# A change to a kernel

A Trainium2 kernel in raw Bass. Each change is traced through the code before it is run; then its result is given, and at the end why.

## The inputs

From the reference program:

~~~python
D_MODEL = 2048
BATCH = 1
SEQ = 512
DEPTH = 1
DEC_BATCH = 8
DEC_SEQ = 1
PAST_LEN = 256
PAGE_SIZE = 128
H_ATT = 8
DK_ATT = 64
DV_ATT = 128
H_RNN = 8
DK_RNN = 128
DV_RNN = 128
D_ATT = H_ATT * DV_ATT
D_RNN = H_RNN * DV_RNN
D_MIX = D_ATT + D_RNN
QK_ATT_W = H_ATT * 2 * DK_ATT
RNN_K_W = H_RNN * DK_RNN
IN_WIDTHS = (QK_ATT_W, QK_ATT_W, D_ATT, RNN_K_W, RNN_K_W, D_RNN, D_RNN)
D_IN = QK_ATT_W * 2 + D_ATT + RNN_K_W * 2 + D_RNN * 2
D_FF = 5632
CONV_W = 3
D_PLE = 256
ROPE_THETA = 10000.0
EPS = 1e-6
Q_BLOCK = 128
RNN_CHUNK = 16
NEG_INF = -1e30
kernel_name = "hymba_diffattn_hgrn2_convffn_step"
~~~

The reference program's inputs, by name, type and shape:

~~~text
x_prompt: float32 [1, 512, 2048]
x_sample: float32 [8, 1, 2048]
p_prompt: float32 [1, 1, 512, 256]
p_sample: float32 [1, 8, 1, 256]
cache_k: float32 [1, 20, 128, 8, 128]
cache_v: float32 [1, 20, 128, 8, 128]
state_rnn: float32 [1, 8, 8, 128, 128]
state_ffn_conv: float32 [1, 8, 2, 5632]
page_table: int32 [8, 2]
norm_mix: float32 [1, 2048]
w_in: float32 [1, 2048, 7168]
q_norm: float32 [1, 64]
k_norm: float32 [1, 64]
lam_q1: float32 [1, 64]
lam_k1: float32 [1, 64]
lam_q2: float32 [1, 64]
lam_k2: float32 [1, 64]
att_out_norm: float32 [1, 128]
rnn_out_norm: float32 [1, 128]
lower_bounds: float32 [2, 1024]
w_out: float32 [1, 2048, 2048]
norm_ffn: float32 [1, 2048]
w_gate: float32 [1, 2048, 5632]
w_up: float32 [1, 2048, 5632]
conv_w: float32 [1, 3, 5632]
conv_b: float32 [1, 5632]
w_down: float32 [1, 5632, 2048]
norm_ple: float32 [1, 2048]
w_ple_gate: float32 [1, 2048, 2048]
w_ple_proj: float32 [1, 256, 2048]
~~~

## The kernel

This version passes the check below. Parts that the changes do not touch are left out, as marked.

~~~python
from contextlib import ExitStack
import numpy as np
import concourse.bass as bass
from concourse import mybir
F32 = mybir.dt.float32
F32R = mybir.dt.float32r
I32 = mybir.dt.int32
ALU = mybir.AluOpType
ACT = mybir.ActivationFunctionType
AX = mybir.AxisListType
P = 128
D = 2048
SEQ = 512
NS = 8
T = SEQ + NS
TH = T // 2
TA = 256
TB = T - TA
HI_AT = TA
HALVES_T = ((0, TA), (TA, T))
LO_AT = ((0, TA), (TA + T, 2 * T))
KT = D // P
# ... lines 23 to 29 left out
FB = D_FF // P
GROUPS = 4
GF = FB // GROUPS
PAIRS_F = (GF + 1) // 2
# ... lines 34 to 42 left out
KC = 8
# ... lines 44 to 53 left out
PRODUCTS = 7
# ... lines 55 to 58 left out
C_FFN = C_OUT + OUT_CHUNKS
C_DOWN = C_FFN + PRODUCTS * FB
C_PLE = C_DOWN + GROUPS * DOWN_CHUNKS
C_END = C_PLE + PLE_CHUNKS
L_FFN = C_FFN // 2
L_DOWN = L_FFN + FB
L_PLE = L_DOWN + GROUPS * DOWN_CHUNKS // 2
# ... lines 66 to 68 left out
U_RING = 4
# ... lines 70 to 111 left out
    def task(self, name, it=0):
# ... lines 113 to 168 left out
def program(nc, a, o):
# ... lines 170 to 173 left out
    def sb(name, shape, dt=F32, into=ctx):
        return into.enter_context(nc.sbuf_tensor(name, shape, dt))
    mix_d = nc.dram_tensor("mix_scratch", [KT, P, T], F32, kind="Internal").ap()
    q_d = nc.dram_tensor("q_scratch", [HEADS, NS * P], F32, kind="Internal").ap()
    xt_d = nc.dram_tensor("x_scratch", [KT, P, T], F32, kind="Internal").ap()
    u_d = nc.dram_tensor("u_scratch", [FB, P, T], F32, kind="Internal").ap()
# ... lines 180 to 190 left out
    act_hi, act_lo = act2[:, :, HI_AT:HI_AT + T], [act2[:, :, a:b] for a, b in LO_AT]
# ... lines 192 to 203 left out
    x_nat = sb("x_nat", [P, 4, D], into=early)
    xs_nat = sb("xs_nat", [NS, D], into=early)
    xT0 = sb("xT0", [P, KT, T], into=early)
    rows_a = sb("rows_a", [P, P], into=early)
    rows_b = sb("rows_b", [P, 2, P], into=early)
# ... lines 209 to 285 left out
    xT = lt("xT", [P, KT, T])
# ... lines 287 to 291 left out
    xT_flat = xT[:, :, :].rearrange("p k t -> p (k t)")
# ... lines 293 to 308 left out
    ffs = xT[:, 7, :]
    p1_copy, u2_copy, p5_copy = [xT[:, 4 + i, TH:T] for i in range(3)]
    conv_new = xT_flat[0:10, 0:GF * P]
    conv_old = xT_flat[:, GF * P:GF * P + 4 * PAIRS_F * NS].rearrange("p (f b w) -> p f b w", b=NS, w=2)
    u_sets = [x_sets_flat[:, 0:GF * 2 * T].rearrange("p (k t) -> p k t", k=GF),
              act2_flat[:, 0:GF * 2 * T].rearrange("p (k t) -> p k t", k=GF)]
    u_raw = w_more_flat[:, 0:U_RING * T].rearrange("p (r t) -> p r t", r=U_RING)
    ffz = w_more_flat[:, U_RING * T:(U_RING + 1) * T]
    U_END = GF * 2 * T
    pT2 = act2_flat[:, U_END:U_END + 4 * T].rearrange("p (k t) -> p k t", k=2)
    pT_hi, pT_lo = pT2[:, :, HI_AT:HI_AT + T], [pT2[:, :, a:b] for a, b in LO_AT]
    act_ple = x_sets_flat[:, :].rearrange("p (k t) -> p k t", k=KT)
    ple_hi, ple_lo = act_ple[:, :, HI_AT:HI_AT + T], [act_ple[:, :, a:b] for a, b in LO_AT]
    p_nat = x_cols_flat[:, 0:5 * PLE].rearrange("p (j c) -> p j c", j=5)
    gate = x_cols_flat[:, 0:T]
    y_t = x_cols_flat[:, T:3 * T].rearrange("p (x t) -> p x t", x=2)
    y_nat = w_more_flat[:, 0:10 * P].rearrange("p (x j c) -> p x j c", x=2, j=5)
    late.close()
# ... lines 327 to 332 stand in the diff
        return M[b][:, 0, 0:2 * NS].rearrange("p (a c) -> p a c", a=2)
    def flat_sets(a, b):
        return x_cols_flat[:, a * TH:b * TH]
    X_BANK = [G[i][:, 0, 0:TH] for i in range(2)]
    Y_BANK, Z_BANK = G[0][:, 1, 0:TH], G[1][:, 1, 0:TH]
    w_landed = [sem(f"w_landed{i}") for i in range(2)]
    w_hi_ready, w_lo_ready, w_used = sem("w_hi_ready"), sem("w_lo_ready"), sem("w_used")
    g_free = [sem(f"product{i}_free") for i in range(2)]
    g_low = [sem(f"product{i}_low_read") for i in range(2)]
    g_sum = [sem(f"product{i}_summed") for i in range(2)]
# ... lines 343 to 345 left out
    def flag(name):
        if name not in S:
            S[name] = sem(name)
        return S[name]
# ... lines 350 to 366 left out
    g_out = [HEADS * 4, HEADS * 3]
    g_rnn = [x + KT // 2 for x in g_out]
    g_ffn = [x + KT // 2 for x in g_rnn]
    g_per_group = KT // 2
    g_ple = [x + GROUPS * g_per_group for x in g_ffn]
    def prep(b, j):
        return C_FFN + PRODUCTS * b + j
    def copy_step(f, i):
        return i + 1 if f == 0 else 5 * f - 1 + 2 * i
    def gate_step(f, i):
# ... lines 377 to 383 stand in the diff
        visit("early", None)
        scratch.close(1)
        for plan, (h0, h1) in zip(plans, spans):
            names = [n for slot in plan for n in slot]
            scratch.place(names)
            visit("heads", (plan, h0, h1))
            scratch.close(h1 - h0)
        scratch.place(["ss_out"])
        visit("out", None)
        scratch.close(1)
# ... lines 394 to 411 left out
    def read(name, it):
        b, v = scratch.task(name, it)
        return free[b], v
    block = ctx.enter_context(nc.Block())
    @block.sync
    def _(sp):
# ... lines 418 to 424 left out
        def load(c, slot, w, k0, n, col):
            src = w[:, bass.ds(k0, n), bass.ds(col, P)]
# ... lines 427 to 429 left out
            sp.dma_start(w_raw[:, slot, 0:n, :], src).then_inc(w_landed[slot], 16)
# ... lines 431 to 434 left out
            if f > 0:
                sp.wait_ge(w_lo_ready, prep(f - 1, (4, 5)[i]) + 1)
            sp.dma_start(raw_up[i], w_up[:, i * KC:(i + 1) * KC, f * P:(f + 1) * P]).then_inc(flag(f"up_in{i}"), 16)
        def down_weights(n):
            g, tile, j = n // DOWN_CHUNKS, n % DOWN_CHUNKS // 2, n % 2
            k0, size = ((0, 6), (6, 5))[j]
            load(C_DOWN + n, j, w_down, g * GF + k0, size, down_tile(g, tile) * P)
        def conv_rows(g):
            rows = a["state_ffn_conv"][0].rearrange("b w f -> (b w) f")
            for i in range(GF):
# ... lines 445 to 454 stand in the diff
        def setup():
            sp.dma_start(const[:, :], a["consts"][:, 0:NKEPT]).then_inc(flag("const_in"), 16)
            sp.dma_start(xs_rows[:, :], a["x_sample"].rearrange("b t (k p) -> (b t k) p", p=P)).then_inc(flag("xs_rows_in"), 16)
# ... lines 458 to 464 stand in the diff
            sp.dma_start(tables[:, :], a["consts"][:, NKEPT:]).then_inc(flag("tables_in"), 16)
            for n, name in enumerate(("lam_q1", "lam_k1", "lam_q2", "lam_k2")):
                sp.dma_start(lamv[:, n, :], a[name].to_broadcast([P, DK])).then_inc(flag("lam_in"), 16)
            sp.dma_start(pages_sb[:, :], a["page_table"].rearrange("b n -> (b n)").rearrange("(o n) -> o n", o=1)).then_inc(flag("pages_in"), 16)
            early_weights(2)
            early_weights(3)
            sp.wait_ge(flag("pages_in"), 16)
        def weights(h, s):
            if s % 2 == 0:
                j = s // 2
                name = BLOCKS[j // 2]
                load(h * HEAD_CHUNKS + j, j % 2, w_in, (j % 2) * KC, KC, h * P + BLOCK_AT[name])
        def x_back(k):
            if k not in MIX_DIRECT:
                sp.wait_ge(flag("act_lo_ready"), KT + k + 1)
            sp.dma_start(xT[:, k, :], xt_d[k]).then_inc(flag(f"tile_in{k}"), 16)
        def mix_back(k):
            sp.dma_start(xT[:, k, :], mix_d[MIX_ORDER[k]]).then_inc(flag(f"tile_in{k}"), 16)
# ... lines 483 to 523 left out
        def visit(what, arg):
# ... lines 525 to 571 left out
            elif what == "ffn":
                def u_store(f):
                    sp.wait_ge(flag("combined"), U_MADE + STEPS_C * f)
                    sp.dma_start(u_d[f], u_out).then_inc(flag("u_stored"), 16)
                for f in range(FB):
# ... lines 577 to 579 left out
                    else:
                        down_weights(0)
                    if f > 0:
                        u_store(f - 1)
                    if f + 1 < FB:
                        load_up(f + 1, 1)
                        load_gate(f + 1, 1)
                    else:
                        down_weights(1)
                    if f % GF == 0 and f + GF < FB:
                        sp.wait_ge(full[0], scratch.task("c_old", f // GF)[1])
# ... lines 591 to 608 stand in the diff
                        if g == 0 and n == 4:
                            sp.wait_ge(flag("u_stored"), FB * 16)
# ... lines 611 to 618 stand in the diff
                            sp.dma_start(p_nat[0:NS, 4, :], a["p_sample"][0, :, 0, :]).then_inc(flag("p_in"), 16)
                        for j in range(2):
                            if g > 0 or n > 1:
                                down_weights(g * DOWN_CHUNKS + 2 * n + j)
                        if g + 1 < GROUPS and 2 <= n < 2 + GF:
                            u_load((g + 1) * GF + n - 2)
            elif what == "ple":
                with sp.Fori(0, KT // 2) as m:
                    for j in range(6):
                        c, col = m * 6 + (C_PLE + j), m * (2 * P) + (j // 3) * P
# ... lines 629 to 639 left out
    def _(pe):
# ... lines 641 to 645 left out
        def task(name, it, waits=(), counts=(), reads=()):
# ... lines 647 to 650 left out
            if others:
                last = [x for x in reads if scratch.at[x] == (1 - b, max(others))][0]
                pe.wait_ge(*read(last, it))
# ... lines 654 to 668 left out
        def small(name, it, h, r):
# ... lines 670 to 678 left out
            elif name in ("v_nat", "k_nat", "i_nat"):
                if name == "v_nat":
                    b = task(name, it, [], [evacuated("v", h)])
                    src = z_v
                elif name == "k_nat":
                    b = task(name, it, [("k_rot_done", n)])
                    src = k_rot
                else:
                    b = task(name, it, [("r_k_done", m)], [evacuated("i", r)])
                    src = z_i
                for j in range(4):
                    turn(M[b][:, 0, j * P:(j + 1) * P], src[:, j * P:(j + 1) * P], P)
                if name == "i_nat":
                    for x, part_ in ((0, src), (1, r_k)):
# ... lines 693 to 695 left out
                else:
                    mm = turn(M[b][0:NS, 1, 0:P], src[:, SEQ:T], P)
# ... lines 698 to 853 left out
        def passes(out, slot, j0, k0, n, first, last, x, wait_k=None, wait_last=None):
            both, near, far = out[:, 0, :], out[:, 0, TA:2 * TA], out[:, 1, 0:TB]
            mm = None
            for j in range(n):
# ... lines 858 to 861 left out
                hi, lo = w_hi[:, slot, j0 + j, :], w_lo[:, slot, j0 + j, :]
                k = k0 + j
                begin, end = first and j == 0, last and j == n - 1
                pe.matmul(both, hi, x[:, k, 0:2 * TA], start=begin, stop=False)
                pe.matmul(far, hi, x[:, k, 2 * TA:TA + T], start=begin, stop=False)
                pe.matmul(far, hi, x[:, k, TA + T:2 * T], start=False, stop=False)
# ... lines 868 to 879 left out
                mm.then_inc(w_used, 1)
                k += n
                if after is not None and j == 0:
                    after()
        sum_task = None
        def visit(what, arg):
            nonlocal sum_task
            if what == "early":
                pe.wait_ge(flag("const_in"), 16)
                pe.wait_ge(flag("xs_rows_in"), 16)
# ... lines 890 to 901 stand in the diff
                turn(M[b][:, 0, 0:NROWS_A], rows_a[0:NROWS_A, :], NROWS_A).then_inc(full[b], 1)
                b = task("rows_b", 0)
# ... lines 904 to 911 stand in the diff
                    x_turn(t, 1)
                sum_task = scratch.task("ssx", 0)
            elif what == "heads":
                plan, h0, h1 = arg
                if h0 == 0:
                    step(plan, 0, 0, None)
                elif h1 == HEADS:
                    for h in range(h0, h1):
                        step(plan, h - 1, h, h - 1)
                else:
# ... lines 922 to 934 left out
            elif what == "ffn":
                def product(f, j, bank, first):
# ... lines 937 to 944 left out
                    for k in range(KC):
# ... lines 946 to 949 left out
                        hi, lo = ring(0, slot)[:, k, :], ring(1, slot)[:, k, :]
                        x_hi, x_lo = x[:, k, 0, at:at + TH], x[:, k, 1, at:at + TH]
                        pe.matmul(bank, hi, x_hi, start=first and k == 0, stop=False, skip_group_check=not first)
                        pe.matmul(bank, hi, x_lo, start=False, stop=False, skip_group_check=not first)
# ... lines 954 to 958 left out
                for f in range(FB):
# ... lines 960 to 970 left out
                    if f % GF == 0:
                        g = f // GF
                        b = task("c_old", g, [("conv_in", g * (16 * GF) + 16 * GF)])
                        for i in range(GF):
# ... lines 975 to 993 left out
            elif what == "down":
                def down_product(g, m, x, wait_u=None):
                    full_product(x, m + (g_ffn[x] + g * g_per_group), m * 4 + (C_DOWN + g * DOWN_CHUNKS + 2 * x), DOWN_TILES, u_sets[g % 2], wait_u)
                for g in range(GROUPS):
# ... lines 998 to 1000 left out
                    down_product(g, 0, 0, ("u_lo_done", g * GF + 1))
# ... lines 1002 to 1062 left out
    def _(act):
        def split(c, c2, slot, n=KC):
            act.wait_ge(w_landed[slot], c2 * 16 + 16)
            if not isinstance(c, int) or c >= 2:
                act.wait_ge(w_used, c - 1)
            act.activation(w_hi[:, slot, 0:n, :], w_raw[:, slot, 0:n, :], ACT.Copy).then_inc(w_hi_ready, 1)
        def take(name, it, waits=()):
# ... lines 1070 to 1074 left out
        def func(out, in_, f, **kw):
            return act.activation(out, in_, f, **kw)
        def small(name, it, h, r):
# ... lines 1078 to 1095 left out
            elif name == "q_turn":
# ... lines 1097 to 1099 left out
                func(q_nat[:, :], M[b][0:NS, 0, 0:P], ACT.Copy).then_inc(free[b], 1)
                act.wait_ge(free[b], scratch.task(name, it)[1])
                act.dma_start(q_d[h:h + 1, :].rearrange("o (y c) -> (o y) c", y=NS), q_nat[:, :]).then_inc(flag("q_out"), 16)
            elif name in ("k_nat", "v_nat"):
# ... lines 1104 to 1107 left out
                act.activation(dst[:, 0:4, :], M[b][:, 0, :].rearrange("p (j d) -> p j d", j=4), ACT.Copy)
                act.activation(dst[0:NS, 4, :], M[b][0:NS, 1, 0:P], ACT.Copy).then_inc(free[b], 1)
# ... lines 1110 to 1122 left out
            elif name.startswith("late_score"):
# ... lines 1124 to 1126 left out
                func(score[:, 1, 0:w], score[:, 1, 0:w], ACT.Copy, scale=row_lam[:, 0:1]).then_inc(flag("second_done"), 1)
# ... lines 1128 to 1131 left out
            elif name in ("w0", "w1", "w2", "w3"):
                i = int(name[-1])
                b = take(name, it)
                func(wT[:, i * (i + 1) // 2:(i + 1) * (i + 2) // 2, :], M[b][:, 0, 0:(i + 1) * P].rearrange("p (j q) -> p j q", j=i + 1), ACT.Copy).then_inc(free[b], 1)
            elif name == "s_out":
                b = take(name, it)
                func(s_o[:, :], M[b][:, 0, 0:P], ACT.Copy).then_inc(free[b], 1)
            elif name == "s_turn":
                b = take(name, it)
                func(oT[:, SEQ:T], M[b][:, 0, 0:NS], ACT.Copy).then_inc(free[b], 1)
            elif name == "att_out":
                b = take(name, it)
                func(oT[:, 0:SEQ], M[b][:, 0, :], ACT.Copy).then_inc(free[b], 1)
# ... lines 1145 to 1148 left out
            elif name == "i_nat":
                b = take(name, it)
                func(i_nat[:, 0:4, :], M[b][:, 0, :].rearrange("p (j d) -> p j d", j=4), ACT.Copy).then_inc(flag("i_nat_done"), 1)
                func(i_nat[0:2 * GROUP_ROWS, 4, :], M[b][0:2 * GROUP_ROWS, 1, 0:P], ACT.Copy)
                func(ks_nat[:, :], M[b][0:2 * GROUP_ROWS, 1, P:2 * P], ACT.Copy).then_inc(free[b], 1)
            elif name == "kh_nat":
                b = take(name, it)
                func(kh_nat[:, :, :], M[b][:, 0, :].rearrange("p (j d) -> p j d", j=4), ACT.Copy).then_inc(free[b], 1)
            elif name == "rnn":
                b = take(name, it)
                func(r_o[:, 0:SEQ], M[b][:, 0, :], ACT.Copy).then_inc(free[b], 1)
            elif name == "s_rnn_turn":
                b = take(name, it)
                func(r_o[:, SEQ:T], M[b][:, 0, 0:NS], ACT.Copy).then_inc(free[b], 1)
# ... lines 1163 to 1170 left out
        def mixed(k, src):
            func(act_hi[:, k, :], src, ACT.Copy).then_inc(flag("act_hi_ready"), 1)
        def mixed_back(k):
            act.wait_ge(flag(f"tile_in{k}"), 16)
            mixed(k, xT[:, k, :])
        def step(plan, it, h, r):
            for s in range(HALVES):
# ... lines 1178 to 1181 left out
                if s % 2 == 0 and (r is not None or s >= 2 * EARLY_CHUNKS - 2):
                    j = s // 2 + 1
                    split((HEADS if h is None else h) * HEAD_CHUNKS + j, (HEADS if h is None else h) * len(BLOCKS) + j // 2, j % 2)
# ... lines 1185 to 1212 left out
                if r is not None and s == 2:
                    act.wait_ge(*read("ssq_a", it))
# ... lines 1215 to 1238 left out
                if r is not None and s == 13:
                    act.wait_ge(*read("upd", it))
                    act.dma_start(o["rnn_prompt"][0, 0, bass.ds(r, 1), :, :].rearrange("h k v -> k (h v)"), state[:, BLOCKS_T - 1, :]).then_inc(flag("state_out"), 16)
                if r is not None and s == 17:
                    act.wait_ge(*read("s_upd", it))
# ... lines 1244 to 1251 left out
        def operand(hi, k, src, gain):
            func(column(hi, k), src, ACT.Copy, scale=gain).then_inc(flag("act_hi_ready"), 1)
        def gain_of(row, k):
            return vecs[:, bass.ds(ROWS_A[row] + k, 1)]
        def squares(n, slot, src):
            if not isinstance(n, int) or n >= 2:
                act.wait_ge(flag("sq_sum_done"), n - 1)
            func(sqx[:, slot, :], src, ACT.Square).then_inc(flag("squares"), 1)
# ... lines 1260 to 1264 left out
        def write_x(i):
            k = slice(i * KC, (i + 1) * KC)
            act.dma_start(xt_d.rearrange("k p t -> p k t")[:, k, :], xT0[:, k, :]).then_inc(flag("xT_written"), 16)
        def x_in_columns(it):
            k = it - 1
            act.wait_ge(flag("x_made"), k * 5)
            for x in range(2):
                act.wait_ge(g_free[x], it + g_rnn[x])
                func(x_piece[:, x:x + 6:5, :], column(xT, k + x * KC).rearrange("p (h t) -> p h t", h=2), ACT.Copy,
                     scale=gain_of("norm_ffn", k + x * KC)).then_inc(flag("x_part"), 1)
        def x_in_sets(it, piece=0):
            hi = column(x_sets[:, :, 0, :], it - 1)
            if piece == 1:
                act.wait_ge(flag("x_part"), 3 * it - 1)
                func(hi[:, 0:2 * TH], flat_sets(0, 2), ACT.Copy).then_inc(flag("x_part"), 1)
            elif piece == 2:
                act.wait_ge(flag("x_made"), it * 5)
                func(hi[:, 2 * TH:], flat_sets(2, 4), ACT.Copy).then_inc(flag("x_part"), 1)
            else:
                act.wait_ge(flag("x_made"), it * 5 - 1)
                func(hi, flat_sets(0, 4), ACT.Copy).then_inc(flag("x_part"), 1)
        def late_high(i):
            act.wait_ge(flag("x_made"), 5 * KC)
            act.wait_ge(w_used, C_FFN)
            func(x_late[:, :, 0, i * TH:(i + 1) * TH], late_source(i), ACT.Copy).then_inc(flag("act_hi_ready"), 1)
# ... lines 1290 to 1298 left out
        def conv_state(f, turned):
            b, v = turned
            g, i = f // GF, f % GF
            act.wait_ge(full[b], v)
            act.wait_ge(flag("conv_out"), g * 32 + 16)
            func(conv_new[:, i * P:(i + 1) * P], M[b][0:10, 0, 0:P], ACT.Copy).then_inc(free[b], 1)
            if i == GF - 1:
                act.wait_ge(free[b], v)
                cols = slice(g * GF * P, (g + 1) * GF * P)
                act.dma_start(o["conv_prompt"][0, 0, :, cols], conv_new[0:2, :]).then_inc(flag("conv_out"), 16)
# ... lines 1309 to 1318 stand in the diff
                act.wait_ge(flag("squares"), 2)
            else:
                act.wait_ge(flag("piece_squares"), n)
            func(x_square, x_nat[:, t, D // 2:D], ACT.Square, accum_out=x_sq[:, 1, t:t + 1]).then_inc(flag("piece_squares"), 1)
        def sample_squares(i):
            act.wait_ge(flag("xs_in"), 16)
            if i > 0:
                act.wait_ge(flag("squares"), i)
            func(x_square[0:NS, :], xs_nat[:, i * (D // 2):(i + 1) * (D // 2)], ACT.Square, accum_out=x_sq[0:NS, i, 4:5]).then_inc(flag("squares"), 1)
        def norm_rows():
            rows = [("norm_mix", 0, 16), ("norm_ffn", 16, 16), ("norm_ple", 32, 16)]
            for name, r, n in rows:
                act.dma_start(rows_a[r:r + n, :], a[name][0].rearrange("(b p) -> b p", p=P)).then_inc(flag("rows_in"), 16)
            act.dma_start(rows_a[48:64, :], a["lower_bounds"].rearrange("r (b p) -> (r b) p", p=P)).then_inc(flag("rows_in"), 16)
            for name, r in (("q_norm", 64), ("k_norm", 65)):
                for m in range(2):
                    act.dma_start(rows_a[r:r + 1, m * DK:(m + 1) * DK], a[name]).then_inc(flag("rows_in"), 16)
            for name, r in (("att_out_norm", 66), ("rnn_out_norm", 67)):
                act.dma_start(rows_a[r:r + 1, :], a[name]).then_inc(flag("rows_in"), 16)
            for j in range(4):
                src = a["conv_w"][0, j] if j < 3 else a["conv_b"][0]
                act.dma_start(rows_b[(j % 2) * FB:(j % 2 + 1) * FB, j // 2, :], src.rearrange("(b p) -> b p", p=P)).then_inc(flag("rows_in"), 16)
        def x_turned(t, i):
            b = take(f"x{t}{i}", 0)
            func(xT0[:, i * 8:i * 8 + 8, t * P:(t + 1) * P], M[b][:, :, :].rearrange("p a (y c) -> p (a y) c", y=4), ACT.Copy).then_inc(free[b], 1)
        def visit(what, arg):
            nonlocal norm_task
            if what == "early":
# ... lines 1347 to 1367 stand in the diff
                split(2, 1, 0)
                act.wait_ge(*read("x21", 0))
                act.wait_ge(*read("x31", 0))
                write_x(1)
                for k in range(KC, KT):
                    operand(act_hi, k, xT0[:, k, :], vec(ROWS_A["norm_mix"] + k))
                b = take("ssx", 0)
                func(two(R[:, :]), m_wide(b), ACT.Ln, scale=1.0 / D, bias=K("eps")).then_inc(free[b], 1)
                act.wait_ge(free[b], scratch.task("ssx", 0)[1])
                func(R[:, :], R[:, :], ACT.Exp, scale=-0.5).then_inc(flag("R_ready"), 1)
                split(3, 1, 1)
# ... lines 1379 to 1391 left out
            elif what == "out":
                for n in range(HALVES // 2 + 1, KT + 2):
                    split(C_OUT + n, (C_OUT + n) // 2, n % 2)
                def out_product(it, x):
                    split(it * 2 + (C_RNN + x + 2), it + (C_RNN // 2 + 1), x)
                    squared_and_stored(it, x)
                def squared_and_stored(it, x):
                    act.wait_ge(g_free[x], it + (g_rnn[x] + 1))
                    squares(it * 2 + (SUM_EARLY + x), x, column(xT, it + x * KC))
# ... lines 1401 to 1403 left out
                    act.dma_start(xt_d[tile, :, :].rearrange("o p t -> p (o t)"), column(xT, it + x * KC)).then_inc(flag("x_spill"), 16)
# ... lines 1405 to 1416 left out
                split(it * 2 + (C_RNN + 3), it + (C_RNN // 2 + 1), 1)
# ... lines 1418 to 1422 left out
            elif what == "ffn":
                def w_part(f, j):
                    i = prep(f, j)
                    if j < 2:
                        act.wait_ge(w_landed[j], (L_FFN + f + 1) * 16)
                        src = raw_gate[j]
                    elif j == 5:
                        act.wait_ge(flag("up_in1"), (f + 1) * 16)
                        src = raw_up[1]
                    else:
                        act.wait_ge(flag("w_summed"), 4 * f + {3: 1, 2: 2, 4: 3, 6: 4}[j])
                        src = {3: raw_gate[0], 2: w_two, 4: raw_up[0], 6: raw_gate[1]}[j]
                    act.wait_ge(w_used, i - SLOT_BEFORE[j] + 1)
                    act.activation(ring(0, RING_SLOT[j]), src, ACT.Copy).then_inc(w_hi_ready, 1)
                def copy_of(f, j, bank, dst, last):
# ... lines 1438 to 1440 left out
                    func(dst, bank, ACT.Copy).then_inc(flag("copied"), 1)
                for f in range(FB):
# ... lines 1443 to 1464 left out
                    if f % GF == 0:
                        b = take("c_old", f // GF, [("act_lo_ready", 2 * KT + 2)])
                        func(conv_old.rearrange("p (x a) b w -> p a x (b w)", a=2),
                             M[b][:, :, 0:PAIRS_F * 16].rearrange("p a (x r) -> p a x r", r=16), ACT.Copy).then_inc(free[b], 1)
                    if f == 0:
                        for k in range(KC):
                            func(x_late[:, k, 0, 2 * TH:3 * TH], xT[:, KC + k, TH:T], ACT.Copy, scale=gain_of("norm_ffn", KC + k)).then_inc(flag("act_hi_ready"), 1)
                    w_part(f, 6)
                    if f > 0:
                        conv_state(f - 1, scratch.task("c_new", f - 1))
# ... lines 1475 to 1490 stand in the diff
                        c = C_DOWN + g * DOWN_CHUNKS + 2 * n + 2
                        l = L_DOWN + g * KT + n + 1
                        split(c, l, 0)
                        if g + 1 < GROUPS and 2 <= n < 2 + GF:
                            u_high((g + 1) * GF + n - 2)
                        split(c + 1, l, 1)
                        if g == 0 and n == 0:
                            conv_state(FB - 1, scratch_ffn.task("c_new", FB - 1))
                        if (g, n // 2) == P_AT and n % 2 == 0:
                            b = take("p_turn", 0)
                            func(pT_hi[:, :, 0:SEQ], M[b][:, :, :], ACT.Copy).then_inc(flag("pT_hi_done"), 1)
                            b = take("ps_turn", 0)
                            func(pT_hi[:, :, SEQ:T], p_samples(b), ACT.Copy).then_inc(flag("pT_hi_done"), 1)
                        if g == GROUPS - 1:
                            act.wait_ge(flag("x_added"), g * KT + n + 1)
                            squares(SUM_EARLY + KT + n, n % 2, xT[:, n, :])
                            if n == 0:
                                act.wait_ge(w_used, C_DOWN + g * DOWN_CHUNKS)
                            operand(ple_hi, n, xT[:, n, :], gain_of("norm_ple", n))
            elif what == "mid":
                norm_task = scratch.task("ss_ffn", 0)
            elif what == "ple":
                def sp_(m, j):
                    c2 = (0, 0, 2, 1, 3, 3)[j % 6] + 4 * (j // 6)
                    split(m * 6 + (C_PLE + j), m * 4 + (L_PLE + c2), j % 2, GATE_TILES)
                def y_out(x, m):
# ... lines 1517 to 1520 left out
                    func(y_nat[:, x, 0:4, :], M[b][:, 0, :].rearrange("p (j d) -> p j d", j=4), ACT.Copy)
                    func(y_nat[0:NS, x, 4, :], M[b][0:NS, 1, 0:P], ACT.Copy).then_inc(free[b], 1)
                    act.wait_ge(free[b], scratch.task(f"y{x}", m)[1])
                    cols = bass.ds(n * P, P)
                    act.dma_start(o["y_prompt"][0].rearrange("(j p) d -> p j d", p=P)[:, :, cols], y_nat[:, x, 0:4, :]).then_inc(flag(f"y_out{x}"), 16)
                    act.dma_start(o["y_sample"][:, 0, cols], y_nat[0:NS, x, 4, :]).then_inc(flag(f"y_out{x}"), 16)
# ... lines 1527 to 1548 left out
    def _(dve):
        def low(c, slot, n=KC):
            dve.wait_ge(w_hi_ready, c + 1)
            dve.tensor_tensor(flat(w_lo[:, slot, 0:n, :]), flat(w_raw[:, slot, 0:n, :]), flat(w_hi[:, slot, 0:n, :]).bitcast(F32),
                              ALU.subtract).then_inc(w_lo_ready, 1)
        def take(name, it, waits=()):
# ... lines 1555 to 1573 left out
        def small(name, it, h, r):
# ... lines 1575 to 1582 left out
            elif name in ("rot_q", "rot_k"):
                z, dst, i, sig = (z_q, q_rot, 1, "q_rot_done") if name == "rot_q" else (z_k, k_rot, 2, "k_rot_done")
                half = DK // 2
                for j in range(0, P, half):
                    src, out = slice(j, j + half), slice(j ^ half, (j ^ half) + half)
                    t = dve.tensor_tensor(rot[out, :], zn[src, :], K("sin")[src, :], ALU.mult)
# ... lines 1589 to 1633 left out
            elif name == "s_score":
# ... lines 1635 to 1638 left out
                dve.wait_ge(*read(name, it))
# ... lines 1640 to 1668 left out
            elif name == "upd":
# ... lines 1670 to 1681 left out
                dve.wait_ge(*read("i_nat", it))
# ... lines 1683 to 1714 left out
        def step(plan, it, h, r):
            for s in range(HALVES):
# ... lines 1717 to 1719 left out
                if h is None and s == 0:
                    for k in range(EARLY_MIXED):
                        mixed(k, xT[:, k, :])
# ... lines 1723 to 1726 left out
                if h is None and s == 0:
                    for k in range(EARLY_MIXED, HEADS):
                        mixed(k, xT[:, k, :])
                if s % 2 == 0 and (r is not None or s >= 2 * EARLY_CHUNKS - 2):
                    j = s // 2 + 1
                    low((HEADS if h is None else h) * HEAD_CHUNKS + j, j % 2)
                for name in late_parts(plan, s):
                    small(name, it, h, r)
                if h is None and s % 2 == 0 and 2 <= s < 2 * HEADS:
                    k = HEADS + s // 2 - 1
                    mixed(k, mix_a[:, :] if k in MIX_DIRECT else xT[:, k, :])
# ... lines 1738 to 1789 left out
        def mixed(k, src):
            dve.wait_ge(flag("act_hi_ready"), KT + k + 1)
            for lo, (a, b) in zip(act_lo, HALVES_T):
                t = dve.tensor_tensor(lo[:, k, :], src[:, a:b], act_hi[:, k, a:b].bitcast(F32), ALU.subtract)
            t.then_inc(flag("act_lo_ready"), 1)
        def out_sum(n):
            dve.wait_ge(w_used, C_OUT + n + 1)
            dve.wait_ge(flag(f"tile_in{n}"), 16 * BACK_AFTER[n])
            added(n % 2, xT[:, n, :], g_out[n % 2] + (n // 2 + 1))
        def operand(sets, k, src, gain, n):
            dve.wait_ge(flag("act_hi_ready"), n)
            hi = column(sets[0], k).bitcast(F32)
            for lo, (a, b) in zip(sets[1], HALVES_T):
                t = dve.scalar_tensor_tensor(column(lo, k), src[:, a:b], gain, hi[:, a:b], ALU.mult, ALU.subtract)
# ... lines 1804 to 1819 left out
        def x_sums_of(it, apart=False):
# ... lines 1821 to 1823 left out
            s3, s4 = [column(xT, it - 1 + (1 - i) * KC)[:, 0:TH] for i in range(2)]
# ... lines 1825 to 1832 left out
        def x_lows(it, piece=0):
            k = it - 1
            hi, lo = [column(x_sets[:, :, h, :], k) for h in range(2)]
            for p, (a, b) in ((0, (0, 4)), (1, (0, 2)), (2, (2, 4))):
                if p == piece:
                    dve.wait_ge(flag("x_part"), it * 3 + p // 2)
                    cols = slice(a * TH, b * TH)
                    dve.tensor_tensor(lo[:, cols], flat_sets(a, b), hi[:, cols].bitcast(F32), ALU.subtract).then_inc(flag("x_made"), 1)
        def late_low(i):
            dve.wait_ge(flag("act_hi_ready"), 2 * KT + i + 1)
            hi, lo = [x_late[:, :, h, i * TH:(i + 1) * TH] for h in range(2)]
            dve.tensor_tensor(lo, late_source(i), hi.bitcast(F32), ALU.subtract).then_inc(flag("act_lo_ready"), 1)
# ... lines 1845 to 1851 stand in the diff
        def add_squares(n, slot):
            dve.wait_ge(flag("squares"), n + 1)
            if not isinstance(n, int) or n > 0:
                dve.wait_ge(flag("sq_sum_done"), n)
            dve.tensor_tensor(sq_sum[:, :], sq_sum[:, :], sqx[:, slot, :], ALU.add).then_inc(flag("sq_sum_done"), 1)
        def zero_sum(n):
            dve.memset(sq_sum[:, :], 0.0).then_inc(flag("sum_zeroed"), 1)
            dve.wait_ge(flag("sum_zeroed"), n)
        def pad(it):
            if scratch.padded:
                b = take("pad", it)
                dve.tensor_copy(pad_out[:, :], M[b][0:32, 0, 0:1]).then_inc(free[b], 1)
        def visit(what, arg):
            if what == "early":
# ... lines 1866 to 1872 stand in the diff
                    dve.tensor_tensor_reduce(x_square_late[:, :], piece, piece, 1.0, 0.0, ALU.mult, ALU.add, x_sq[:, i, t:t + 1]).then_inc(flag("late_squares"), 1)
                    squared += 1
                def x_turned(t, i):
                    b = take(f"x{t}{i}", 0)
                    dve.tensor_copy(xT0[:, i * 8:i * 8 + 8, t * P:(t + 1) * P], M[b][:, :, :].rearrange("p a (y c) -> p (a y) c", y=4)).then_inc(free[b], 1)
# ... lines 1878 to 1889 stand in the diff
                dve.wait_ge(*read("x20", 0))
                low(0, 0)
                for k in range(KC):
                    operand((act_hi, act_lo), k, xT0[:, k, :], vec(ROWS_A["norm_mix"] + k), k + 1)
                low(1, 1)
                x_squares(3, 0)
                x_turned(1, 1)
                x_squares(3, 1)
                x_turned(3, 1)
                low(2, 0)
# ... lines 1900 to 1908 left out
                low(3, 1)
# ... lines 1910 to 1946 left out
            elif what == "out":
                for n in range(HALVES // 2 - 1, KT):
                    out_sum(n)
                    low(C_OUT + n + 2, n % 2)
                zero_sum(1)
                def out_added(it, x):
                    dve.wait_ge(w_used, it * 2 + (C_RNN + x + 1))
                    dve.wait_ge(g_free[x], it + g_rnn[x])
                    added(x, column(xT, it + x * KC), it + (g_rnn[x] + 1))
                def out_product(it, x):
                    out_added(it, x)
                    low(it * 2 + (C_RNN + x + 2), x)
# ... lines 1959 to 1973 left out
                low(C_FFN + 1, 1)
                x_lows(KC, 1)
                pad(0)
            elif what == "ffn":
                def w_low(f, j):
                    dve.wait_ge(w_hi_ready, prep(f, j) + 1)
                    slot = RING_SLOT[j]
                    src = {0: raw_gate[0], 1: raw_gate[1], 2: w_two, 3: raw_gate[0], 4: raw_up[0], 5: raw_up[1], 6: raw_gate[1]}[j]
                    dve.tensor_tensor(flat(ring(1, slot)), flat(src), flat(ring(0, slot)).bitcast(F32), ALU.subtract).then_inc(w_lo_ready, 1)
# ... lines 1983 to 2003 left out
                def conv(f):
# ... lines 2005 to 2008 left out
                    g, i = f // GF, f % GF
# ... lines 2010 to 2026 left out
                for f in range(FB):
# ... lines 2028 to 2053 left out
                    w_low(f, 5)
                    if f == 0:
                        late_low(1)
                        for k in range(KC):
                            dve.wait_ge(flag("act_hi_ready"), 2 * KT + k + 3)
                            dve.scalar_tensor_tensor(x_late[:, k, 1, 2 * TH:3 * TH], xT[:, KC + k, TH:T], vec(ROWS_A["norm_ffn"] + KC + k),
                                                     x_late[:, k, 0, 2 * TH:3 * TH].bitcast(F32), ALU.mult, ALU.subtract).then_inc(flag("act_lo_ready"), 1)
                        dve.wait_ge(flag("sum_zeroed"), 2)
                    w_low(f, 6)
                    up_far(f)
# ... lines 2064 to 2083 stand in the diff
                        dve.memset(sq_sum[:, :], 0.0).then_inc(flag("sum_zeroed"), 1)
                    for n in range(KT):
                        x, k = n % 2, down_tile(g, n)
                        c = C_DOWN + g * DOWN_CHUNKS + 2 * n + 2
                        low(c, 0)
                        if g + 1 < GROUPS and 2 <= n < 2 + GF:
                            u_low((g + 1) * GF + n - 2)
                        dve.wait_ge(w_used, c)
                        if g > 0 or n > 0:
                            dve.wait_ge(flag("x_added"), g * KT + n)
                        scaled(x, ffz, g_ffn[x] + g * g_per_group + n // 2 + 1)
                        low(c + 1, 1)
                        dve.wait_ge(g_sum[x], HEADS * PER_HEAD[x] + g * g_per_group + n // 2 + 1)
                        if g == 0:
                            dve.wait_ge(flag(f"tile_in{k}"), 16 * BACK_AFTER[k] + 16)
                        dve.tensor_tensor(xT[:, k, :], xT[:, k, :], ffz, ALU.add).then_inc(flag("x_added"), 1)
# ... lines 2100 to 2106 left out
                        if g == GROUPS - 1:
                            dve.wait_ge(flag("sum_zeroed"), 3)
                            add_squares(SUM_EARLY + KT + n, x)
                            operand((ple_hi, ple_lo), n, xT[:, n, :], vec(ROWS_A["norm_ple"] + n), 2 * KT + KC + n + 3)
            elif what == "mid":
                pad(0)
            elif what == "ple":
                def ple(m, x, first=False, last=False):
                    n = m * 2 + x
                    c = C_PLE + 3 * x
                    low(m * 6 + (c + 2), x % 2, GATE_TILES)
                    if not last:
                        low(m * 6 + (c + 3), (x + 1) % 2, GATE_TILES)
# ... lines 2120 to 2123 left out
                    if not last:
                        low(m * 6 + (c + 4), x % 2, GATE_TILES)
# ... lines 2126 to 2136 left out
                    dve.tensor_tensor(y_t[:, x, :], column(xT, n), gate[:, :], ALU.add).then_inc(flag("y_done"), 1)
# ... lines 2138 to 2158 left out
_INS = ["x_prompt", "x_sample", "p_prompt", "p_sample", "cache_k", "cache_v", "state_rnn", "state_ffn_conv", "page_table",
# ... lines 2160 to 2188 left out
~~~

## The check

Each version is built for the chip and then run in the instruction-level simulator with its race detector on. The run must end, and the outputs must be finite and agree with the reference within bounds. A version can fail by a data race, a semaphore race, a deadlock, NaN or inf, wrong values, a read of memory that it has not written, or a refusal by the build. The simulator fills memory that was never written with NaN and refuses most reads of bytes that still belong to an earlier tile.

## Change 1, to the kernel above

~~~diff
--- before.py
+++ after.py
@@ -327,6 +327,10 @@
     acts.close()
     G = [ctx.enter_context(nc.psum_tensor(f"product{i}", [P, 2, 512], F32)) for i in range(2)]
     M = [ctx.enter_context(nc.psum_tensor(f"scratch{i}", [P, 2, 512], F32)) for i in range(2)]
+    def u_landing(n):
+        return xT[:, KC + n, :] if n < KC else u_raw[:, n % U_RING, :]
+    def u_landed(n):
+        return (flag(f"landed{n}"), 32) if n < KC else (flag(f"u_in{n % U_RING}"), ((n - KC) // U_RING + 1) * 16)
     def late_source(i):
         return xT[:, (1 - i) * KC:(2 - i) * KC, 0:TH]
     def p_samples(b):
@@ -377,7 +381,7 @@
         return 5 * f + 5 + 2 * i if f + 1 < FB else 5 * f + 4 + i
     def down_tile(g, n):
         return DOWN_FIRST[n] if g == 0 else n
-    early_names = ["xs", "x00", "x10", "rows_a", "rows_b", "x20", "x30", "x01", "x11", "x21", "x31", "ssx"]
+    early_names = ["xs", "x00", "x10", "x20", "x30", "rows_a", "rows_b", "x01", "x11", "x21", "x31", "ssx"]
     def phases(visit):
         scratch.base = [0, 0]
         scratch.place(early_names)
@@ -445,10 +449,10 @@
                 j = (i % 2) * GROUP_ROWS
                 sp.dma_start(conv_in[j:j + 2 * NS, i // 2, :], rows[:, bass.ds(g * (GF * P) + i * P, P)]).then_inc(flag("conv_in"), 16)
         def u_load(n):
-            if n >= U_RING:
+            if n >= KC + U_RING:
                 sp.wait_ge(flag("u_lo_done"), n - U_RING + 1)
             sp.wait_ge(flag("u_stored"), (n + 1) * 16)
-            sp.dma_start(u_raw[:, n % U_RING, :], u_d[n]).then_inc(flag(f"u_in{n % U_RING}"), 16)
+            sp.dma_start(u_landing(n), u_d[n]).then_inc(u_landed(n)[0], 16)
         def early_weights(c):
             blk, half = FIRST_ORDER[c]
             load(c, c % 2, w_in, half * KC, KC, BLOCK_AT[BLOCKS[blk]])
@@ -458,7 +462,7 @@
             for i in range(2):
                 cols = slice(i * (D // 2), (i + 1) * (D // 2))
                 for t in range(4):
-                    sp.dma_start(x_nat[:, t, cols], a["x_prompt"][0, t * P:(t + 1) * P, cols]).then_inc(flag(f"x_in{t}{i}"), 16)
+                    sp.dma_start(x_nat[:, t, cols], a["x_prompt"][0, t * P:(t + 1) * P, cols]).then_inc(flag(f"landed{t * 2 + i}"), 16)
                 if i == 0:
                     sp.dma_start(xs_nat[:, :], a["x_sample"].rearrange("b t d -> (b t) d")).then_inc(flag("xs_in"), 16)
                 early_weights(i)
@@ -591,18 +595,19 @@
                         conv_rows(f // GF + 1)
                     if f == FB - 2:
                         sp.wait_ge(flag("act_lo_ready"), 2 * KT + 2 + KC)
-                        for k in range(KC, KT):
-                            sp.dma_start(xT[:, k, :], xt_d[k]).then_inc(flag(f"tile_in{k}"), 16)
+                        for i in range(KC):
+                            u_load(i)
                 sp.wait_ge(flag("w_summed"), 4 * FB)
                 sp.wait_ge(w_lo_ready, prep(FB - 1, 5) + 1)
-                for i in range(U_RING):
+                for i in range(KC, GF):
                     u_load(i)
                 down_weights(2)
-                down_weights(3)
-                for i in range(U_RING, GF):
-                    u_load(i)
-                    if i == U_RING + 1:
-                        u_store(FB - 1)
+                sp.wait_ge(flag("u_lo_done"), KC)
+                for k in range(KC, KT):
+                    sp.dma_start(xT[:, k, :], xt_d[k]).then_inc(flag(f"tile_in{k}"), 16)
+                    if k == KC + 1:
+                        down_weights(3)
+                u_store(FB - 1)
             elif what == "down":
                 for g in range(GROUPS):
                     for n in range(KT):
@@ -611,8 +616,8 @@
                             b, v = scratch_ffn.task("c_new", FB - 1)
                             sp.wait_ge(full[b], v)
                             sp.wait_ge(flag("conv_out"), 16 + GROUPS * 2 * 16)
-                            for k in range(KC):
-                                sp.dma_start(xT[:, k, :], xt_d[k]).then_inc(flag(f"tile_in{k}"), 16)
+                        if g == 0 and 4 <= n < 4 + KC:
+                            sp.dma_start(xT[:, n - 4, :], xt_d[n - 4]).then_inc(flag(f"tile_in{n - 4}"), 16)
                         if g == 0 and n == 8:
                             for j in range(4):
                                 sp.dma_start(p_nat[:, j, :], a["p_prompt"][0, 0, j * P:(j + 1) * P, :]).then_inc(flag("p_in"), 16)
@@ -890,12 +895,12 @@
                 b = task("xs", 0)
                 turn(M[b][:, 0, 0:P], xs_rows[:, :], P).then_inc(full[b], 1)
                 def x_turn(t, i):
-                    pe.wait_ge(flag(f"x_in{t}{i}"), 16)
+                    pe.wait_ge(flag(f"landed{t * 2 + i}"), 16)
                     b = task(f"x{t}{i}", 0)
                     for y in range(8):
                         mm = turn(M[b][:, y // 4, (y % 4) * P:(y % 4 + 1) * P], x_nat[:, t, (i * 8 + y) * P:(i * 8 + y + 1) * P], P)
                     mm.then_inc(full[b], 1)
-                for t in range(2):
+                for t in range(4):
                     x_turn(t, 0)
                 pe.wait_ge(flag("rows_in"), 14 * 16)
                 b = task("rows_a", 0)
@@ -904,8 +909,6 @@
                 for j in range(2):
                     mm = turn(M[b][:, 0, j * 2 * FB:(j + 1) * 2 * FB], rows_b[0:2 * FB, j, :], 2 * FB)
                 mm.then_inc(full[b], 1)
-                for t in range(2, 4):
-                    x_turn(t, 0)
                 split_ready(0)
                 part(0, 0, 0, 0, KC, True, False, act2, ("act_lo_ready", 1)).then_inc(w_used, 1)
                 for t in range(4):
@@ -1309,10 +1312,10 @@
                 act.dma_start(o["conv_sample"][0, :, 1, cols], conv_new[2:10, :]).then_inc(flag("conv_out"), 16)
         def u_high(n):
             g, i = n // GF, n % GF
-            act.wait_ge(flag(f"u_in{n % U_RING}"), (n // U_RING + 1) * 16)
+            act.wait_ge(*u_landed(n))
             if i == 0:
                 act.wait_ge(w_used, prep(FB - 1, 3) + 1 if g == 0 else C_DOWN + (g - 1) * DOWN_CHUNKS)
-            func(u_sets[g % 2][:, i, HI_AT:HI_AT + T], u_raw[:, n % U_RING, :], ACT.Copy).then_inc(flag("u_hi_done"), 1)
+            func(u_sets[g % 2][:, i, HI_AT:HI_AT + T], u_landing(n), ACT.Copy).then_inc(flag("u_hi_done"), 1)
         norm_task = None
         def piece_squares(t, n):
             if n == 0:
@@ -1347,21 +1350,20 @@
                 norm_rows()
                 b = take("xs", 0)
                 func(xT0[:, :, SEQ:T], M[b][:, 0, 0:P].rearrange("p (c y) -> p y c", c=NS), ACT.Copy).then_inc(free[b], 1)
-                for i in range(2):
-                    sample_squares(i)
                 x_turned(0, 0)
                 x_turned(2, 0)
                 split(0, 0, 0)
                 act.wait_ge(*read("rows_a", 0))
                 act.wait_ge(*read("rows_b", 0))
                 act.wait_ge(*read("x20", 0))
-                act.wait_ge(*read("x30", 0))
                 for k in range(KC):
                     operand(act_hi, k, xT0[:, k, :], vec(ROWS_A["norm_mix"] + k))
                 write_x(0)
                 split(1, 0, 1)
+                for i in range(2):
+                    sample_squares(i)
                 for t in range(3):
-                    act.wait_ge(flag(f"x_in{t}1"), 16)
+                    act.wait_ge(flag(f"landed{t * 2 + 1}"), 16)
                     piece_squares(t, t)
                 x_turned(0, 1)
                 x_turned(2, 1)
@@ -1475,16 +1477,16 @@
                     if f + 1 < FB:
                         w_part(f + 1, 0)
                         w_part(f + 1, 1)
-                split(C_DOWN, L_DOWN, 0)
                 for i in range(U_RING):
                     u_high(i)
+                split(C_DOWN, L_DOWN, 0)
+                for i in range(U_RING, KC):
+                    u_high(i)
                 split(C_DOWN + 1, L_DOWN, 1)
+                for i in range(KC, GF):
+                    u_high(i)
                 first_tap(FB - 1)
-                for i in range(U_RING, U_RING + 2):
-                    u_high(i)
                 silu(FB - 1)
-                for i in range(U_RING + 2, GF):
-                    u_high(i)
             elif what == "down":
                 for g in range(GROUPS):
                     for n in range(KT):
@@ -1845,7 +1847,7 @@
         def u_low(n):
             dve.wait_ge(flag("u_hi_done"), n + 1)
             sets, i = u_sets[n // GF % 2], n % GF
-            src, hi = u_raw[:, n % U_RING, :], sets[:, i, HI_AT:HI_AT + T].bitcast(F32)
+            src, hi = u_landing(n), sets[:, i, HI_AT:HI_AT + T].bitcast(F32)
             for (t0, t1), (a, b) in zip(HALVES_T, LO_AT):
                 t = dve.tensor_tensor(sets[:, i, a:b], src[:, t0:t1], hi[:, t0:t1], ALU.subtract)
             t.then_inc(flag("u_lo_done"), 1)
@@ -1866,7 +1868,7 @@
                 squared = 0
                 def x_squares(t, i):
                     nonlocal squared
-                    dve.wait_ge(flag(f"x_in{t}{i}"), 16)
+                    dve.wait_ge(flag(f"landed{t * 2 + i}"), 16)
                     if squared > 0:
                         dve.wait_ge(flag("late_squares"), squared)
                     piece = x_nat[:, t, i * (D // 2):(i + 1) * (D // 2)]
@@ -1878,12 +1880,12 @@
                 x_squares(0, 0)
                 x_squares(1, 0)
                 x_turned(1, 0)
+                x_squares(2, 0)
+                x_turned(3, 0)
                 b = take("rows_a", 0)
                 dve.tensor_copy(vecs[:, 0:NROWS_A], M[b][:, 0, 0:NROWS_A]).then_inc(free[b], 1)
                 b = take("rows_b", 0)
                 dve.tensor_copy(vecs[:, NROWS_A:NCOLS], M[b][:, 0, 0:4 * FB]).then_inc(free[b], 1)
-                x_squares(2, 0)
-                x_turned(3, 0)
                 dve.wait_ge(*read("rows_a", 0))
                 dve.wait_ge(*read("rows_b", 0))
                 dve.wait_ge(*read("x00", 0))
@@ -2064,20 +2066,21 @@
                     if f + 1 < FB:
                         w_low(f + 1, 0)
                         w_difference(f + 1, 1)
+                    else:
+                        for i in range(U_RING):
+                            u_low(i)
                     up_near(f)
                     if f + 1 < FB:
                         w_difference(f + 1, 2)
                 low(C_DOWN, 0)
-                for i in range(U_RING):
+                for i in range(U_RING, KC):
                     u_low(i)
+                low(C_DOWN + 1, 1)
                 gate_far(FB - 1)
-                low(C_DOWN + 1, 1)
+                for i in range(KC, GF):
+                    u_low(i)
                 conv(FB - 1)
-                for i in range(U_RING, U_RING + 2):
-                    u_low(i)
                 u_product(FB - 1)
-                for i in range(U_RING + 2, GF):
-                    u_low(i)
             elif what == "down":
                 for g in range(GROUPS):
                     if g == GROUPS - 1:
~~~

### Trace

1. The hunks in order.
 - Helpers `u_landing(n)` (xT tile 8+n for n<8, else ring slot n%4) and `u_landed(n)` (semaphore `landed{n}` at 32, else `u_in{n%4}`).
 - `early_names`: x20, x30 go before rows_a, rows_b.
 - `u_load`: ring wait from n>=12, new landing and semaphore.
 - `x_in{t}{i}` becomes `landed{2t+i}` (SP, PE, ACT, DVE).
 - SP ffn tail: u_load(0..7) at f=42; tiles 8..15 come back after `u_lo_done` 8; `down_weights(3)` and `u_store(43)` move.
 - SP down: tiles 0..7 come back one per n=4..11.
 - PE early: four x_turn(t,0) before the row turns.
 - ACT `u_high` and DVE `u_low`: new sources.
 - ACT early: sample_squares later, wait on x30 removed.
 - ACT and DVE ffn tails: new order of u_high and u_low.
 - DVE early: x_squares(2,0) and x_turned(3,0) before the rows.

2. Constants: D_FF=5632, so FB=44, GF=11, KC=8, T=520, TH=260. `u_landing(0..7)` gives xT tiles 8..15, each 520 wide, equal to a `u_d[n]` row. The indices 2t+i run 0..7, exactly `landed0..7`.

3. Is `landed{n}` a semaphore with two meanings at once? The first increment (16) is the x_nat load. The waits at 16 are on PE, DVE and ACT in the early phase. The second increment comes from u_load at f=42, after SP passed `act_lo_ready` at 2*KT+2+KC, a value DVE reaches only after the f=0 products' operands and after ACT's part of them. PE's early waits precede products that the same chain had to pass. So no wait at 16 can be met by the second load, and 32 needs both. `u_in` starts afresh: n=8 → u_in0 at 16, n=12 → u_in0 at 32, n=43 → u_in3, (35//4+1)*16=144; loads to that semaphore are n=11,15,...,43, nine of them. It closes.

4. Are xT tiles 8..15 free at f=42? `conv_new` covers 0..1407 and `conv_old` 1408..1599 of the flat row, so tiles 0..3; the copies lie in tiles 4..6, `ffs` in 7. The last readers of tiles 8..15 are late_source and `xT[:, KC + k, TH:T]`. DVE's eighth x_late subtraction raises `act_lo_ready` to 2*KT+2+KC, and it waited on ACT's high copies. The wait before u_load is that value. `sp.wait_ge(flag("u_stored"), (n + 1) * 16)` covers the DRAM read of u_d.

5. May tile 8+k be reloaded from xt_d while u still lies there? SP waits `u_lo_done` >= 8. u_low(n) waits `u_hi_done` n+1, so all eight reads by ACT and DVE are complete. Each tile still gets one `tile_in` increment here, as before, so `16 * BACK_AFTER[k] + 16` still counts right.

6. The ring. u_load(8..10) takes slots 0..2 with no u_lo wait, but after `w_summed` 4*FB and `w_lo_ready` prep(43,5)+1, the waits that formerly guarded slots 0..3. n=11 (g=0, n=2 of down) takes slot 3, untouched as ring so far. n=12 takes slot 0 and waits `u_lo_done` 9, thus u 8 is read. n=43 waits 41, thus u 39 is read. No overwrite.

7. u_high(0..3) now stands before `split(C_DOWN, L_DOWN, 0)`, which waited w_used C_DOWN-1 (product j=5 of f=43 done). Did that wait protect x_sets, which u_sets[0] overwrites? The remaining wait is w_used prep(43,3)+1, products 0..3. x_sets holds four column sets (4*TH = 1040 wide), and x_late holds three. At f=0 the third late piece precedes `w_low(f, 6)` and `late_low(1)` sits beside w_low(f,5), which fits products 4, 5, 6 reading x_late. The lines of the product map are left out, so this is the fit of four plus three. u_sets[1], in act2, still waits all of C_DOWN. u_low writes the low parts after u_hi_done, hence after the same wait. It closes on that reading.

8. Deadlock in the ffn tail. DVE now does u_low(0..3) before up_near(43). These need ACT's u_high(0..3), which stand after w_part(43,6) and conv_state(42). In an ordinary trip DVE's `w_low(f + 1, 0)` sits at the same place and needs ACT's w_part(f+1,0), also behind conv_state(f-1); so that position already waits for the same ACT work. The extra waits are `landed` 32 (issued at f=42) and product 3, which precedes what up_near combines. No cycle.

9. Further on: DVE low(C_DOWN) needs ACT split(C_DOWN), behind only u_high(0..3); u_low(4..7) needs u_high(4..7), already loaded. low(C_DOWN+1) needs split(C_DOWN+1), with its weight chunk loaded in f=43 and product 6 finished. Could product 6 wait for gate_far(43), now later? gate_far(43) combines results of f=43, and ordinarily runs in the next trip; PE's wait lines are left out, but nothing printed makes product 6 wait for it. u_high(8..10) needs only SP loads that precede down_weights(2). Then first_tap, conv, u_product follow.

10. SP in turn: u_load(8..10), down_weights(2) (needs low(C_DOWN) at most, by slot reuse), wait `u_lo_done` 8, tiles 8 and 9, down_weights(3), tiles 10..15, u_store(43). DVE reaches u_low(7) and low(C_DOWN+1) before u_product(43), so u_store(43)'s `combined` wait is satisfiable, and nothing DVE needs before it sits behind it on SP.

11. Down, g=0. Tiles 0..7 come back at n=4..11, after the n=4 waits on u_stored FB*16, c_new and conv_out, which still precede all of them on SP. DVE at step n needs tile DOWN_FIRST[n] (values left out). For tiles 8..15 first, tile j is wanted at n=8+j and issued by SP at n=4+j. Even tile 7 wanted at n=8 is safe: SP at n=11 has behind it weights 20 and 21, which by slot reuse need lows 18 and 19; DVE does these at n=8 (c = C_DOWN+18 and c+1) before its `tile_in` wait. u_load(19) at SP n=10 needs u_lo_done 17, done at DVE n=7.

12. Early phase: do the banks stay consistent? Taking the tasks alternately, bank 0 holds xs, x10, x30, rows_b, x11, x31; bank 1 holds x00, x20, rows_a, x01, x21, ssx. The swap moves pairs, so parity holds. Consumers follow PE's order: ACT x00, x20; DVE x10, x30, rows_a, rows_b. No circular wait: x20 needs only x00 freed by ACT.

13. Does the removed `read("x30", 0)` leave ACT's operand and write_x(0) reading unwritten columns 384..511? ACT still waits on rows_b, and DVE issues x_turned(3,0) before its rows_b copy. rows_b is the fourth in bank 0, so free[0]>=4 includes x30's third increment. Likewise DVE's own rows_b wait covers its x10 and x30 writes, where the Trainium skill's VectorE page warns that the drain alone does not make a same-engine read after write safe.

14. sample_squares moves behind split(1). Its second call waits `squares` 1, piece_squares(0) waits `squares` 2; counts stay two. DVE's steps up to low(1,1) need nothing of ACT's later than operands and split(1), which come before it on ACT. The consumer of x_sq is left out but the sum task is last in the early list.

15. Weighing: every printed access closes. The riskiest new access is u_high(0..3) writing x_sets ahead of the split; `act.wait_ge(w_used, prep(FB - 1, 3) + 1 ...)` closes it, provided products 4..6 read x_late. Next is tiles 8..15 as landing, closed by `act_lo_ready` at 2*KT+2+KC before the loads and by `sp.wait_ge(flag("u_lo_done"), KC)` before the tiles are reloaded. The forecast is a pass, with residual risk in the left-out PE waits.

Verdict before the run: it passes the check (chance of passing: 83 in 100).

### Result

The version passed the check.

## Why change 1 passed

A near version failed with a semaphore race:

~~~text
SemaphoreRace: Activation (I-22880) waits for semaphore $165 u_in0 >= 16, which can be met by SP (I-1217) (incremented it to 16) and also by SP (I-1225) (incremented it to 32): on hardware the wait may pass after either.
~~~

From that version to this one:

~~~diff
--- before.py
+++ after.py
@@ -330,4 +330,6 @@
     def u_landing(n):
         return xT[:, KC + n, :] if n < KC else u_raw[:, n % U_RING, :]
+    def u_landed(n):
+        return (flag(f"landed{n}"), 32) if n < KC else (flag(f"u_in{n % U_RING}"), ((n - KC) // U_RING + 1) * 16)
     def late_source(i):
         return xT[:, (1 - i) * KC:(2 - i) * KC, 0:TH]
@@ -451,5 +453,5 @@
                 sp.wait_ge(flag("u_lo_done"), n - U_RING + 1)
             sp.wait_ge(flag("u_stored"), (n + 1) * 16)
-            sp.dma_start(u_landing(n), u_d[n]).then_inc(flag(f"u_in{n % U_RING}"), 16)
+            sp.dma_start(u_landing(n), u_d[n]).then_inc(u_landed(n)[0], 16)
         def early_weights(c):
             blk, half = FIRST_ORDER[c]
@@ -461,5 +463,5 @@
                 cols = slice(i * (D // 2), (i + 1) * (D // 2))
                 for t in range(4):
-                    sp.dma_start(x_nat[:, t, cols], a["x_prompt"][0, t * P:(t + 1) * P, cols]).then_inc(flag(f"x_in{t}{i}"), 16)
+                    sp.dma_start(x_nat[:, t, cols], a["x_prompt"][0, t * P:(t + 1) * P, cols]).then_inc(flag(f"landed{t * 2 + i}"), 16)
                 if i == 0:
                     sp.dma_start(xs_nat[:, :], a["x_sample"].rearrange("b t d -> (b t) d")).then_inc(flag("xs_in"), 16)
@@ -894,5 +896,5 @@
                 turn(M[b][:, 0, 0:P], xs_rows[:, :], P).then_inc(full[b], 1)
                 def x_turn(t, i):
-                    pe.wait_ge(flag(f"x_in{t}{i}"), 16)
+                    pe.wait_ge(flag(f"landed{t * 2 + i}"), 16)
                     b = task(f"x{t}{i}", 0)
                     for y in range(8):
@@ -1311,5 +1313,5 @@
         def u_high(n):
             g, i = n // GF, n % GF
-            act.wait_ge(flag(f"u_in{n % U_RING}"), (n // U_RING + 1) * 16)
+            act.wait_ge(*u_landed(n))
             if i == 0:
                 act.wait_ge(w_used, prep(FB - 1, 3) + 1 if g == 0 else C_DOWN + (g - 1) * DOWN_CHUNKS)
@@ -1362,5 +1364,5 @@
                     sample_squares(i)
                 for t in range(3):
-                    act.wait_ge(flag(f"x_in{t}1"), 16)
+                    act.wait_ge(flag(f"landed{t * 2 + 1}"), 16)
                     piece_squares(t, t)
                 x_turned(0, 1)
@@ -1867,5 +1869,5 @@
                 def x_squares(t, i):
                     nonlocal squared
-                    dve.wait_ge(flag(f"x_in{t}{i}"), 16)
+                    dve.wait_ge(flag(f"landed{t * 2 + i}"), 16)
                     if squared > 0:
                         dve.wait_ge(flag("late_squares"), squared)
~~~

The place most easily broken is the completion count of the reloaded u tiles. `u_load(0..7)` now issues without the ring wait, since `if n >= KC + U_RING:` guards only from n=12. Loads 0 and 4 can therefore both be in flight with no consumer between them.

In the near version both incremented `flag(f"u_in{n % U_RING}")`, that is `u_in0`. The message shows it: ACT's wait for `u_in0 >= 16` can be met by the SP increment to 16 and by the one to 32. Only `u_load` raises that name, in order of n, so those two are the loads of n=0 and n=4. Two DMAs finish in no fixed order, and the Trainium skill's DMA page says that two in flight on one semaphore can fill each other's count, and asks for one semaphore per in-flight slot.

`u_landed` is the line that keeps it right: `(flag(f"landed{n}"), 32) if n < KC`. Each of the eight loads has its own semaphore, shared only with one early x_nat load that was waited for at 16 long before.

From n=8 the ring names remain, and two loads on one name are separated by the `u_lo_done` wait at `n - U_RING + 1`, which follows ACT's wait on the earlier load. In the kernel before the change, the same wait from n=4 did that work.

On a chip. No chip run of this version is shown, and a pass in the simulator leaves that open.

The trace in hindsight. The forecast was right. Step 3 decided it: `landed{n}` at 16, then 32, and `u_in` restarting at n=8. It tested the two meanings of one name; it did not say why eight separate names are needed, though step 6 supplies the ring's ordering.

Step 11 holds in "weights 20 and 21, which by slot reuse need lows 18 and 19": at n=11, when tile 7 is issued, SP has already issued weights through n=10, `2 * n + j` = 20 and 21; reuse of the two slots needs chunks 18 and 19, whose lows DVE does at n=8 as c = C_DOWN + 2*8 + 2 = C_DOWN+18 and C_DOWN+19. Its `low(c + 1, 1)` precedes the `tile_in` wait too; only the words "tile 7 wanted at n=8" rest on a guess, DOWN_FIRST being left out.

Two counts in the trace are one too high, since the wait is `n - U_RING + 1`. In step 6, n=43 waits for `u_lo_done` 40, not 41, which is exactly u 0..39. In step 11, `u_load(19)` needs `u_lo_done` 16, not 17, and DVE reaches it with u_low(15) at n=6, not n=7. Neither slip changes the conclusion of its step.

Steps 7 and 9 rested on left-out product lines; the pass settles both for the simulator.

To carry over. When a change lets more DMAs be in flight before their consumer's wait, check that every load which a wait on a semaphore does not count is ordered after that wait or after the completion of the loads that the wait counts, or else has its own semaphore.
